# A change to a kernel

A Trainium2 kernel in raw Bass. Each change is traced through the code before it is run; then its result is given, and at the end why.

## The inputs

From the reference program:

~~~python
D_MODEL = 1024
BATCH = 1
SEQ = 1024
DEPTH = 2
DEC_BATCH = 1
DEC_SEQ = 32
PAST_LEN = 128
CHUNK = 64
N_META = 16
HEAD_DIM = 64
N_HEADS = 8
N_KV_HEADS = 2
N_GROUPS = N_HEADS // N_KV_HEADS
IDX_HEADS = 4
IDX_DIM = 64
ROT_DIM = HEAD_DIM // 4
ROPE_THETA = 500000.0
CONV_DIM = D_MODEL // 2
CONV_WIDTH = 3
D_FF = 4 * D_MODEL
TOPK_MAX = 256
Q_BLOCK = 128
EPS = 1e-6
Q_COLS = N_HEADS * HEAD_DIM
KV_COLS = N_KV_HEADS * HEAD_DIM
END_Q = Q_COLS
END_K = END_Q + KV_COLS
END_V = END_K + KV_COLS
END_IQ = END_V + IDX_HEADS * IDX_DIM
END_IK = END_IQ + IDX_DIM
END_IW = END_IK + IDX_HEADS
END_CB = END_IW + CONV_DIM
END_CC = END_CB + CONV_DIM
END_CX = END_CC + CONV_DIM
END_GA = END_CX + D_MODEL
D_IN = END_GA + D_MODEL
kernel_name = "hybrid_dsa_shortconv_stream_step"
_drawn_inputs = setup_inputs
def setup_inputs(seed: int = 0) -> dict:
    key = jax.random.key(seed)
    ks = jax.random.split(key, 16)
    f32 = jnp.float32
    def nrm(k, shape, scale):
        return jax.random.normal(k, shape, f32) * scale
    return {
        "x_prompt": nrm(ks[0], (BATCH, SEQ, D_MODEL), 1.0),
        "x_sample": nrm(ks[1], (DEC_BATCH, DEC_SEQ, D_MODEL), 1.0),
        "cache_k": nrm(ks[2], (DEPTH, DEC_BATCH, PAST_LEN, N_KV_HEADS, HEAD_DIM), 1.0),
        "cache_v": nrm(ks[3], (DEPTH, DEC_BATCH, PAST_LEN, N_KV_HEADS, HEAD_DIM), 1.0),
        "cache_kidx": nrm(ks[4], (DEPTH, DEC_BATCH, PAST_LEN, IDX_DIM), 1.0),
        "state_conv": nrm(ks[5], (DEPTH, DEC_BATCH, CONV_WIDTH - 1, CONV_DIM), 1.0),
        "meta_tokens": nrm(ks[6], (N_META, D_MODEL), 1.0),
        "norm_gains": 1.0 + nrm(ks[7], (DEPTH, 4, D_MODEL), 0.05),
        "w_in": nrm(ks[8], (DEPTH, D_MODEL, D_IN), D_MODEL ** -0.5),
        "conv_w": nrm(ks[9], (DEPTH, CONV_WIDTH, CONV_DIM), CONV_WIDTH ** -0.5),
        "w_attn_out": nrm(ks[10], (DEPTH, Q_COLS, D_MODEL), Q_COLS ** -0.5),
        "w_conv_out": nrm(ks[11], (DEPTH, CONV_DIM, D_MODEL), CONV_DIM ** -0.5),
        "w_o": nrm(ks[12], (DEPTH, D_MODEL, D_MODEL), D_MODEL ** -0.5),
        "w_up": nrm(ks[13], (DEPTH, D_MODEL, D_FF), D_MODEL ** -0.5),
        "w_down": nrm(ks[14], (DEPTH, D_FF, D_MODEL), D_FF ** -0.5),
    }
def setup_inputs(seed=0):
    import zlib
    import numpy as np
    out = dict(_drawn_inputs(seed))
    spreads = {}
    factors = {}
    for name, (base, spread) in spreads.items():
        noise = np.random.default_rng([zlib.crc32(name.encode()), seed]).standard_normal(out[name].shape)
        drawn = base * np.exp(spread * noise) if base else spread * noise
        out[name] = __import__('jax').numpy.asarray(drawn.astype(out[name].dtype))
    for name, factor in factors.items():
        out[name] = (out[name] * factor).astype(out[name].dtype)
    return out
~~~

## The kernel

This version passes the check below. Parts that the changes do not touch are left out, as marked.

~~~python
import numpy as np
import concourse.bass as bass
from concourse import mybir
from contextlib import ExitStack
F32, F32R, U32, BF16 = mybir.dt.float32, mybir.dt.float32r, mybir.dt.uint32, mybir.dt.bfloat16
I32 = mybir.dt.int32
ALU, ACT, AX = mybir.AluOpType, mybir.ActivationFunctionType, mybir.AxisListType
P = 128
D_MODEL, SEQ, DEPTH, DEC_SEQ, PAST = 1024, 1024, 2, 32, 128
CHUNK, N_META, HD, NH, NKV, NIDX, ROT = 64, 16, 64, 8, 2, 4, 16
CONV, D_FF, TOPK_P, TOPK_S, EPS = 512, 4096, 256, 40, 1e-6
GROUP = NH // NKV
# ... lines 13 to 19 left out
QWL = [n // 8 * 2 for n in TL]
# ... lines 21 to 25 left out
SPECIAL = SEQ // P
MS = N_META + DEC_SEQ
ORDER = [SPECIAL] + list(range(SPECIAL))
ROWS = [P] * SPECIAL + [MS]
# ... lines 30 to 75 left out
EXT = [N_META + P * (i + 1) for i in range(SPECIAL)] + [MS + PAST]
# ... lines 77 to 95 left out
def key_tiles(t):
    if t == SPECIAL:
        return [(0, SEQ, MS, SPECIAL), (MS, PAST0, PAST, SPECIAL + 1)]
    return [(N_META + P * j, P * j, P, j) for j in range(t + 1)] + [(0, META0, N_META, SPECIAL)]
# ... lines 100 to 106 left out
MT_AT = (DEC_SEQ, 0, 64)
NST = MT_AT[2] + N_META
NGRP = 9 * NKV
# ... lines 110 to 138 left out
def build(nc, d):
    ctx = ExitStack()
    with ctx:
        names = set()
        def sem(name):
            assert name not in names
            names.add(name)
            return ctx.enter_context(nc.semaphore(name))
# ... lines 147 to 157 left out
        def at(name, shape, dt, offset):
            return nc.alloc_sbuf_tensor_at(name, shape, dt, offset=offset)
# ... lines 160 to 165 left out
        r_q = region(10 * 256 * 4 + 2 * NCOL * 4)
        r_w = region(4 * 1024 * 4)
        X = at("X", [P, KT, T], F32, r_x)
# ... lines 169 to 178 left out
        def area(p, ra, rh):
# ... lines 180 to 186 left out
            return (put("WQ", [P, KT, 2, QC], F32R, ra),
# ... lines 188 to 202 left out
                    put("PA", [P, 2 * GROUP, LONG], F32, rk + 12288),
                    put("O2", [P, 2, 2, P], F32, rk + 12288 + 2 * GROUP * LONG * 4),
# ... lines 205 to 214 left out
        assert len(AREA[0][UNIT_SK]) == 8
        PB = at("PB", [P, GROUP, LONG], F32, r_x)
        assert GROUP * LONG <= SC_COLS
        def prob(PA, i, g):
            return PA[:, i % 3 * GROUP + g, :] if i % 3 < 2 else PB[:, g, :]
        V = at("V", [P, 10, NKV * HD], F32, r_q)
        IK = at("IK", [P, 2, NCOL], F32R, r_q + 10 * 256 * 4)
        SQ = at("SQ", [P, 2, T], F32, r_q)
        SS = at("SS", [P, T], F32, r_q + 2 * ROW)
        RS = at("RS", [P, T], F32, r_q + 3 * ROW)
        W = at("W", [P, 2, 2, KT, P], F32R, r_w)
        WF = ([at("WF%d" % i, [P, 2, HALF, P], F32R, r_w + 4096 * i) for i in range(4)]
              + [at("WF%d" % (4 + i), [P, 2, HALF, P], F32R, r_x + (o * T * 4 + 31) // 32 * 32) for i, o in enumerate((0, 1, 3))])
        WS = {f: at("WS%d" % f, [P, 2, HALF, P], F32, r_w + 4096 * f) for f in (2, 3)}
        S4F = at("S4F", [P, HALF, P], F32, r_x + (2 * T * 4 + 31) // 32 * 32)
        TB = [at("TB%d" % i, [P, HWM], F32, r_x + ((4 + i) * T * 4 + 31) // 32 * 32) for i in range(4)]
        DW = [at("DW%d" % i, [P, 2, UNITK, P], F32R, o)
              for i, o in enumerate((r_w, r_w + 2 * UCOLS * 4, r_q + 3 * ROW, r_q))]
        M1 = at("M1", [P, HWM], F32, r_q + 2 * ROW)
        U2 = at("U2", [P, HWM], F32, r_q + 2 * ROW + HWM * 4)
        U3 = at("U3", [P, HWM], F32, r_q + 4 * ROW)
        assert 2 * HWM * 4 <= ROW and 4 * ROW + HWM * 4 <= 10 * 256 * 4 + 2 * NCOL * 4
# ... lines 237 to 240 left out
        assert 3 * QC * 4 <= NBLK * P * 4 + 4384
        R0 = at("R0", [P, EXT[7]], F32, r_e)
        KH = at("KH", [P, 4, P], F32R, r_w + NBLK * P * 4 + 4384)
        assert NBLK * P * 4 + 4384 + 2048 <= 16384 and QC * 4 <= 4384 and EXT[7] <= QC
        r_m = r_x + SC_COLS * 4
        R1 = at("R1", [P, EXT[7]], F32, r_m)
        QH = at("QH", [P, NH, P], F32R, r_m + 4160)
        PR = at("PR", [P, 3, PAST], F32, r_q + 4 * NKV * HD * 4)
        assert 4160 + 4096 <= MB_COLS * 2 and 3 * PAST <= 4 * NKV * HD
# ... lines 250 to 263 stand in the diff
        RAW = own("RAW", [P, 2, QC], F32)
        DR = [RAW[:, 0, 0:UCOLS], RAW[:, 1, 0:UCOLS], at("DR2", [P, UCOLS], F32, r_q + 2 * ROW)[:, :],
              at("DR3", [P, UCOLS], F32, r_w + 4 * UCOLS * 4)[:, :]]
        assert 2 * UCOLS * 4 <= 2 * ROW and UCOLS * 4 <= ROW and 5 * UCOLS * 4 <= 16384
        assert 3 * ROW + 2 * UCOLS * 4 <= 10 * 256 * 4 + 2 * NCOL * 4
# ... lines 269 to 273 left out
        CST = own("CST", [P, sum(CONST_COLS.values())], F32)
# ... lines 275 to 287 left out
        LEAST = own("LEAST", [P, 3 * GROUP], F32)
        TAIL = own("TAIL", [P, GROUP], F32)
        DEN = own("DEN", [P, 3 * GROUP], F32)
        RDEN = own("RDEN", [P, 3 * GROUP], F32)
# ... lines 292 to 294 left out
        PS = ctx.enter_context(nc.psum_tensor("PS", [P, 8, 512], F32))
        def bank(b, n=3, l=0):
            return PS[:, b:b + n, 0:CWL[l]]
        def ch(ap):
            return ap.rearrange("p (c n) -> p c n", c=NCH)
        flat = PS[:, :, :].rearrange("p b n -> p (b n)")
# ... lines 301 to 325 left out
        mt_clear, vm_made, mt_hi, mt_made = sem("mt_clear"), sem("vm_made"), sem("mt_hi"), sem("mt_made")
# ... lines 327 to 330 left out
        cc_drained, conv_drained, conv_step = sem("cc_drained"), sem("conv_drained"), sem("conv_step")
        conv_hi, conv_lo, conv_out = sem("conv_hi"), sem("conv_lo"), sem("conv_out")
        conv_tap = sem("conv_tap")
        qs_in, ks_in = [sem("qs_in0"), sem("qs_in1"), sem("qs_in2")], [sem("ks_in%d" % i) for i in range(len(KEY_PARTS))]
        logit_done, masked, tail_masked = sem("logit_done"), sem("masked"), sem("tail_masked")
# ... lines 336 to 341 stand in the diff
        item_done, item_drained = sem("item_done"), sem("item_drained")
        sqc_made, sqc_added, sqd_made, sqd_added = (
            sem("sqc_made"), sem("sqc_added"), sem("sqd_made"), sem("sqd_added"))
        sumc_done, meanc_made, stdc_done, rsc_step, dnc_made, rsc_bcast, rsc_copied = (
            sem("sumc_done"), sem("meanc_made"), sem("stdc_done"), sem("rsc_step"), sem("dnc_made"),
# ... lines 347 to 364 left out
        N_TOP = {SPECIAL: TOPK_S // 8 * 2, 1: (EXT[1] - TOPK_P) // 8 * 2 + 3}
        N_TOPK = 8 + sum(N_TOP.values()) + 8 * 7 + 1 + len(SEARCHED) * (BITS + 1) + 4 + 2 * BITS
# ... lines 367 to 371 left out
        def slot(l, i):
            return PS[:, 2 * (i % 4):2 * (i % 4) + 2, 0:QWL[l]]
# ... lines 374 to 385 left out
            return l * len(SUMMED) + SUMMED.index(n) + 1
        STEPS = [(a, kv, kt) for a in range(9) for kv in range(NKV) for kt in range(len(key_tiles(ORDER[a])))]
        NU = len(STEPS)
        def rows_at(u):
# ... lines 390 to 395 stand in the diff
        block = ctx.enter_context(nc.Block())
        @block.sync
        def _(sp):
            sp.dma_start(X[:, 4:KT, side(0)], d["xT"][:, 4:KT, side(0)]).then_inc(x_in[0], 16)
            sp.dma_start(CST[:, :], d["consts"]).then_inc(inputs_in, 16)
            sp.wait_ge(x_in[0], 32)
            for l in range(DEPTH):
                for k in range(KT):
# ... lines 404 to 406 left out
                    if l == 0 and 2 <= k < 5:
                        sp.dma_start(RX[:, k - 2, :], d["w_qkv"][k]).then_inc(rx_in[k - 2], 16)
                        continue
                    if l == 0 and k == 5:
                        sp.dma_start(V[:, 9, :], d["past_v"][0]).then_inc(past_in, 16)
# ... lines 412 to 423 left out
                for n in range(NUNIT):
# ... lines 425 to 427 left out
                    elif n < 2:
                        sp.wait_ge(raw_split, l * NRAW + KT + S_DOWN + 2)
                    elif n == 2:
# ... lines 431 to 460 left out
        def _(g_):
# ... lines 462 to 464 left out
            def split(hi, lo, raw, count):
                one = ones[:, 0:1].broadcast_to(list(raw.shape))
                g_.tensor_tensor(hi, raw, one, ALU.mult).then_inc(hi_split, 1)
                g_.wait_ge(hi_split, count)
                g_.tensor_tensor(lo, raw, hi.bitcast(F32), ALU.subtract).then_inc(raw_split, 1)
            def wq_lo(l, k):
                WQ = AREA[l][0]
                g_.wait_ge(wq_hi, l * KT + k + 1)
                g_.tensor_tensor(WQ[:, k, 1, :], raw_q(l, k), WQ[:, k, 0, :].bitcast(F32), ALU.subtract)\
                  .then_inc(raw_split, 1)
            def edge_add(l, i, j):
# ... lines 476 to 481 left out
                else:
                    g_.wait_ge(sqe_added, n)
                    g_.tensor_tensor(S0[:, :], SQE[:, j % 2, :], S0[:, :], ALU.add).then_inc(sqe_added, 1)
            for k in range(KT):
                wq_lo(0, k)
            for l in range(DEPTH):
                (WQ, A, ALO, CU, CY, CB, CC, GS, WR, SQC, SQD, DNC, H, HN, KS, QS, PA, O2, WD, FB, FL, SK, TT, TF, WE) = AREA[l]
# ... lines 489 to 494 left out
                for s in range(2):
# ... lines 496 to 498 left out
                        g_.wait_ge(ks_stored, (l + 1) * 9 * 16)
                        g_.wait_ge(cache_out, (l + 1) * 9 * 16)
                    g_.wait_ge(raw_in[s], (l * (NRAW // 2) + KT // 2 + 2) * 16)
                    split(W[:, s, 0, :, :].rearrange("p k n -> p (k n)"),
# ... lines 503 to 509 stand in the diff
                            g_.wait_ge(raw_in[s], (l * (NRAW // 2) + KT // 2 + g + 1) * 16)
                            g_.wait_ge(slab_done, l * NDONE + g * 2 + s - 1 - other)
                            split(W[:, s, 0, :, :].rearrange("p k n -> p (k n)"),
                                  W[:, s, 1, :, :].rearrange("p k n -> p (k n)"),
                                  RAW[:, s, 0:KT * P], l * NSPLIT + g * 2 + s + 1 - before)
                split_slabs(2, S_WO // 2)
                for j in range(KT + 2):
                    i = S_WO + j
                    g_.wait_ge(raw_in[i % 2], (l * (NRAW // 2) + KT // 2 + i // 2 + 1) * 16)
                    if j == 0:
                        g_.wait_ge(slab_done, l * NDONE + S_WO - 1)
                        hi, lo = W[:, 0, 0, :, :], W[:, 0, 1, :, :]
                    elif j < KT:
                        g_.wait_ge(slab_done, l * NDONE + S_WO)
                        hi, lo = WR[:, j - 1, 0, :, :], WR[:, j - 1, 1, :, :]
                    else:
                        g_.wait_ge(item_done, l * len(ITEMS) + NCH)
                        g_.wait_ge(slab_done, l * NDONE + S_WO)
                        hi, lo = W[:, j - KT, 0, :, :], W[:, j - KT, 1, :, :]
                    split(hi.rearrange("p k n -> p (k n)"), lo.rearrange("p k n -> p (k n)"),
                          RAW[:, i % 2, 0:KT * P], l * NSPLIT + i + 1)
                for c in range(NCH):
                    for j in range(KT):
# ... lines 533 to 539 left out
                        else:
                            g_.wait_ge(sqd_added, i)
                            g_.tensor_tensor(ss, SQD[:, j % 2, 0:CWL[l]], ss, ALU.add).then_inc(sqd_added, 1)
# ... lines 543 to 545 left out
                def forms(g, first=False):
                    n = l * NSTR + g
                    i = (l * (NRAW // 2) + KT // 2 + (S_UP + NPLAIN) // 2 + g + 1) * 16
                    def lo(f, value, done):
                        g_.wait_ge(form_hi, n * NPROD + f + 1)
                        g_.tensor_tensor(WF[f][:, 1, :, :], value, WF[f][:, 0, :, :].bitcast(F32), ALU.subtract)\
# ... lines 552 to 554 left out
                    g_.tensor_tensor(S1F[:, :, :], a21, a22, ALU.add).then_inc(sum_made, 1)
                    lo(0, a11, form_made)
# ... lines 557 to 561 left out
                    g_.tensor_tensor(WS[2][:, 1, :, :], S1F[:, :, :], a11, ALU.subtract).then_inc(sum_made, 1)
# ... lines 563 to 566 left out
                    g_.tensor_tensor(S4F[:, :, :], a12, WS[2][:, 1, :, :], ALU.subtract).then_inc(sum_made, 1)
# ... lines 568 to 570 left out
                    g_.tensor_tensor(WS[3][:, 1, :, :], a21, a11, ALU.subtract).then_inc(sum_made, 1)
# ... lines 572 to 581 left out
                for n in range(NUNIT):
                    hi, lo = (DW[n % 4][:, w, :, :].rearrange("p k n -> p (k n)") for w in range(2))
                    g_.wait_ge(unit_hi, l * NUNIT + n + 1)
                    g_.tensor_tensor(lo, unit_value(l, n), hi.bitcast(F32), ALU.subtract).then_inc(unit_lo, 1)
                for j in range(KT):
                    i = S_DOWN + j
                    g_.wait_ge(raw_in[i % 2], (l * (NRAW // 2) + KT // 2 + i // 2 + 1) * 16)
                    if j == 0:
                        g_.wait_ge(unit_done, (l + 1) * NUNIT - 2)
                        hi, lo = W[:, 0, 0, :, :], W[:, 0, 1, :, :]
                    else:
                        g_.wait_ge(unit_done, (l + 1) * NUNIT)
                        hi, lo = WD[:, j - 1, 0, :, :], WD[:, j - 1, 1, :, :]
# ... lines 595 to 604 left out
                else:
                    g_.wait_ge(xt_edge[2], DEPTH * 16)
                    for j in TAIL_ROWS:
                        x = X[:, j, side(2, l)]
                        g_.wait_ge(edge_scaled, (l * NCH + 2) * KT + j + 1)
                        g_.tensor_tensor(x, x, XR[:, j, 0:CWL[l]], ALU.add).then_inc(x_tail, 1)
        @block.tensor
        def _(pe):
# ... lines 613 to 679 left out
            for l in range(DEPTH):
# ... lines 681 to 830 left out
                def logits(i, g):
                    a, kv = divmod(i, NKV)
                    t = ORDER[a]
                    m, k = ROWS[t], ROW_NO[i, g]
                    if kv == 0 and (i, g - 1) not in ROW_NO:
                        if a != 2 and a < 4:
                            part = (a + 1) // 2
                            pe.wait_ge(ks_in[part], (l + 1) * (32 if part == 1 else 16))
                        pe.wait_ge(qs_in[a % 3], (l * 3 + a // 3 + 1) * 16)
                    if k >= 2:
                        before, q = ROW_UNITS[k - 2]
                        if q < 0:
                            pe.wait_ge(tail_masked, (l * NKV + before % NKV + 1) * GROUP)
                        else:
                            pe.wait_ge(masked, (l * NGRP + before) * GROUP + q + 1)
                    c0 = 1024 * (k % 2) + SHIFT[t]
                    if g < 0:
                        units = [(q, N_META * q, 0, N_META) for q in range(GROUP)]
                    else:
                        units = [(g, dst, key, w) for dst, key, w in row_pieces(t)]
                    for q, dst, key, w in units:
                        for x in range(2):
                            last = nc.tensor.matmul(flat[0:m, c0 + dst:c0 + dst + w],
                                                    QS[:, a % 3, GROUP * kv + q, 0:m],
                                                    KS[:, 2 * kv + x, key:key + w],
                                                    start=(x == 0), stop=(x == 1))
                    last.then_inc(logit_done, 1)
                def turn_p(u):
                    a, kv, kt = STEPS[u]
                    t, i = ORDER[a], NKV * a + kv
                    m = ROWS[t]
                    dst, _, w, _ = key_tiles(t)[kt]
                    if u >= 2:
                        pe.wait_ge(pt_made, l * NU + u - 1)
                    if w == N_META:
                        pe.wait_ge(mt_made, (l * (NGRP - NKV) + i - NKV + 1) * 2)
                    for g in range(GROUP):
                        if kt == 0:
                            pe.wait_ge(p_ready, (l * NGRP + i) * GROUP + g + 1)
                        if w == N_META:
                            last = nc.tensor.transpose(PS[0:NST, 4 + u % 2, g * m:(g + 1) * m],
                                                       MT[0:m, i % 2, g, :].bitcast(F32), cst["ident"][0:m, 0:m])
                        else:
                            last = nc.tensor.transpose(PS[0:w, 4 + u % 2, g * m:(g + 1) * m],
                                                       prob(PA, i, g)[0:m, dst:dst + w], cst["ident"][0:m, 0:m])
                    last.then_inc(turned_p, 1)
                def values(u):
                    a, kv, kt = STEPS[u]
                    t = ORDER[a]
                    m = ROWS[t]
                    _, _, w, vt = key_tiles(t)[kt]
                    pe.wait_ge(pt_made, l * NU + u + 1)
# ... lines 883 to 904 stand in the diff
                        pe.wait_ge(masked, (l + 1) * NGRP * GROUP)
                        slab_in(l, S_MERGE + g * 2 + s)
                        pe.wait_ge(merge_drained, l * NMERGE + g * 2 + s + 1)
                        slab(l, g, s, 3, A, range(4, 8), signal=False, cw=CWL[l])
                        pe.wait_ge(o_hi, (l + 1) * 18)
                        pe.wait_ge(o_lo, (l + 1) * 18)
# ... lines 911 to 922 left out
                for n, (j, c) in enumerate(ITEMS):
                    if j == 0:
                        continue
# ... lines 926 to 1102 left out
        def _(act):
            def copy(out, in_):
                return nc.scalar.activation(out, in_, ACT.Copy)
# ... lines 1106 to 1127 left out
            def h_rows(l, i, js):
                H, HN = AREA[l][12:14]
                for j in js:
                    act.wait_ge(hn_made, (l * NCH + i) * KT + j + 1)
                    copy(H[:, 0, j, side(i)], HN[:, j, side(i)]).then_inc(hq_hi, 1)
            def wq_high(l, ks):
                for k in ks:
# ... lines 1135 to 1141 left out
                    copy(AREA[l][0][:, k, 0, :], raw_q(l, k)).then_inc(wq_hi, 1)
            def past(l):
# ... lines 1144 to 1147 left out
                act.dma_start(V[:, 9, :], d["past_v"][l:l + 1].rearrange("a p x n -> p (a x n)")).then_inc(past_in, 16)
                act.dma_start(PR[:, :, :], d["past_k"][l:l + 1].rearrange("a p x n -> p (a x) n")).then_inc(past_in, 16)
            def past_split(l):
                act.wait_ge(past_in, (l + 1) * 32)
                copy(IK[:, 0, KEY0 + PAST0:NCOL], PR[:, 0, :]).then_inc(past_hi, 1)
                copy(KH[:, 0:4:2, :], PR[:, 1:3, :]).then_inc(past_hi, 1)
            act.dma_start(X[:, 0:4, side(0)], d["xT"][:, 0:4, side(0)]).then_inc(x_in[0], 16)
            act.wait_ge(inputs_in, 16)
            copy(identr[:], cst["ident"][:]).then_inc(consts_ready, 1)
# ... lines 1157 to 1175 left out
            for l in range(DEPTH):
# ... lines 1177 to 1188 left out
                def copy_out(n):
# ... lines 1190 to 1197 left out
                    for b in range(3):
                        act.wait_ge(proj_done, nn * 3 + b + 1)
                        copy(SB[0:m, b * QG:(b + 1) * QG], PS[0:m, b, 0:QG]).then_inc(sb_copied, 1)
# ... lines 1201 to 1207 left out
                def stage(n):
# ... lines 1209 to 1216 left out
                    copy(ST[0:m, 0:12, 0:HD],
                         SB[0:m, 0:C_IK].rearrange("p (h c) -> p h c", c=HD)).then_inc(st_hi, 1)
                    for half in range(2):
                        copy(ST[0:m, 12:18:2, half * HD:(half + 1) * HD],
                             SB[0:m, C_IK:C_V].rearrange("p (h c) -> p h c", c=HD)).then_inc(st_hi, 1)
# ... lines 1222 to 1232 left out
                def cc_copy(j):
# ... lines 1234 to 1236 left out
                    copy(ch(CC[:, :]), bank(conv_bank(3 * j))).then_inc(cc_drained, 1)
# ... lines 1238 to 1253 left out
                for n, t in enumerate(ORDER):
# ... lines 1255 to 1279 left out
                    copy(KH[:, :, 0:m], PS[:, 3, :].rearrange("p (h n) -> p h n", h=4)[:, :, 0:m])\
# ... lines 1281 to 1290 left out
                def conv_hi_copy(j):
                    act.wait_ge(conv_drained, l * 8 + 2 * j + 2)
                    copy(A[:, 0, 4 + j, :], CB[:, :]).then_inc(conv_hi, 1)
# ... lines 1294 to 1300 left out
                def gate(g, s, rows):
# ... lines 1302 to 1306 left out
                    act.dma_start(rows, GS[:, s, 0:TL[l]]).then_inc(gates_stored[s], 16)
                def q_load(a):
                    m = ROWS[ORDER[a]]
                    act.dma_start(QS[:, a % 3, :, 0:m].bitcast(F32), d["qs_keep"][ORDER[a], :, :, 0:m])\
# ... lines 1311 to 1325 left out
                k_load(0)
                act.wait_ge(half_h, l * 2 + 2)
                q_load(0)
                k_load(1)
                gate(NGATE // 2 - 1, 1, d["gates"][NGATE - 1, :, 0:TL[l]])
# ... lines 1331 to 1336 stand in the diff
                    act.wait_ge(o_made, (l * 18 + i + 1) * 2)
                    copy(A[:, 0, 2 * kv:2 * kv + 2, t * P:t * P + m], O2[:, i % 2, :, 0:m]).then_inc(o_hi, 1)
                def exponent(i, g):
                    t, c = ORDER[i // NKV], i % 3 * GROUP + g
                    m, row = ROWS[t], prob(PA, i, g)[0:ROWS[t], 0:EXT[t]]
                    act.wait_ge(masked, (l * NGRP + i) * GROUP + g + 1)
                    nc.scalar.activation(row, row, ACT.Exp, bias=LEAST[0:m, c:c + 1], scale=-1.0,
                                         accum_out=DEN[0:m, c:c + 1]).then_inc(exp_done, 1)
                for g in range(GROUP):
                    exponent(0, g)
                behind = [(1, g) for g in range(GROUP)]
                i = 0
                for u, (a, kv, kt) in enumerate(STEPS):
                    t = ORDER[a]
                    m, w = ROWS[t], key_tiles(t)[kt][2]
# ... lines 1352 to 1369 stand in the diff
                def gate_load(i, s):
                    for buf, i0 in ((GA, 0), (GB, 8)):
                        act.dma_start(buf[:, s, 0:TL[l]], d["gates"][bass.ds(i0 + i, 1), :, 0:TL[l]]
                                      .rearrange("a p c -> p (a c)")).then_inc(gate_in[s], 16)
                def merge_tile(g, s, more):
                    n = l * NMERGE + g * 2 + s
                    act.wait_ge(merge_step, n + 1)
                    copy(H[:, 0, bass.ds(g * 2 + s, 1), 0:TL[l]].rearrange("p a n -> p (a n)"), MM[:, s, 0:TL[l]])\
# ... lines 1378 to 1382 left out
                act.wait_ge(pv_done, (l + 1) * NU)
# ... lines 1384 to 1389 left out
                for s in range(2):
                    n = l * NMERGE + NMERGE - 2 + s
                    act.wait_ge(merge_step, n + 1)
                    copy(H[:, 0, NMERGE - 2 + s, 0:TL[l]], MM[:, s, 0:TL[l]]).then_inc(m_hi, 1)
                def wo_item(n):
# ... lines 1395 to 1398 left out
                    nc.scalar.activation(SQC[:, n % 3, 0:CWL[l]], PS[:, n % 6, 0:CWL[l]], ACT.Square).then_inc(sqc_made, 1)
                    copy(X[:, j, c * CWL[l]:(c + 1) * CWL[l]], PS[:, n % 6, 0:CWL[l]]).then_inc(item_drained, 1)
# ... lines 1401 to 1404 left out
                def std_c(e):
                    mean_root(mid_no(l, e), PS[0:PIECE, 6, e * 3:e * 3 + 3])
                def rs_c(e):
                    c = EVENTS[e][1]
                    act.wait_ge(rsc_bcast, mid_no(l, e) + 1)
                    copy(RS[:, c * CWL[l]:(c + 1) * CWL[l]], PS[:, 7, 0:CWL[l]]).then_inc(rsc_copied, 1)
# ... lines 1411 to 1458 left out
                def t_high(i):
                    hw = 2 * QWL[l]
                    for k in range(HALF):
# ... lines 1462 to 1465 left out
                        copy(TT[:, i, 0, k, 0:hw], TF[:, i, 1, k, 0:hw]).then_inc(t_hi, 1)
# ... lines 1467 to 1485 left out
                def form_high(g, f, first=False):
# ... lines 1487 to 1498 left out
                    copy(WF[f][:, 0, :, :], value[f]).then_inc(form_hi, 1)
# ... lines 1500 to 1529 left out
                def form_first_high(kk):
                    k, cols = first_slot(l, kk)
                    if kk < NFORM - 1:
                        act.wait_ge(f_in[kk // HALF], (l * 7 + 1) * 16)
                        copy(H[:, 0, k, cols], HN[:, k, cols]).then_inc(f_hi, 1)
                    else:
                        act.wait_ge(up_sq, (l + 1) * NSQ - 3)
                        copy(H[:, 0, k, cols], SQ[:, 0, quad(l, 0)]).then_inc(f_hi, 1)
# ... lines 1538 to 1550 left out
                def form_highs(q, kks):
                    for kk in kks:
                        act.wait_ge(f_in[kk // HALF], (l * 7 + q + 1) * 16)
                        copy(FB[q % 2][:, 0, kk, 0:2 * QWL[l]], FL[q % 2][:, kk, 0:2 * QWL[l]]).then_inc(f_hi, 1)
                def unit_high(n):
# ... lines 1556 to 1570 left out
                    copy(DW[n % 4][:, 0, :, :].rearrange("p k n -> p (k n)"), unit_value(l, n)).then_inc(unit_hi, 1)
# ... lines 1572 to 1578 left out
                def a_high(j):
                    act.wait_ge(a_in[j // HALF], (l + 1) * 16)
                    copy(A[:, 0, j, 0:4 * QWL[l]], ALO[:, j, 0:4 * QWL[l]]).then_inc(a_hi, 1)
# ... lines 1582 to 1602 left out
                with act.Fori(0, GFORM) as g:
                    def rows(r_):
# ... lines 1605 to 1672 left out
                def down_square(m):
# ... lines 1674 to 1678 left out
                    nc.scalar.activation(PS[:, 4 + m % 2, 0:CWL[l]], X[:, j, side(i, l)], ACT.Square).then_inc(dsq_made, 1)
# ... lines 1680 to 1732 left out
        def _(dve):
            V_ = nc.vector
            def newton(q, dn):
# ... lines 1736 to 1742 left out
                V_.scalar_tensor_tensor(s, s, 0.5, r, ALU.mult, ALU.add).then_inc(rsc_step, 1)
# ... lines 1744 to 1752 left out
            def edge_add(l, i, j):
# ... lines 1754 to 1759 left out
                else:
                    dve.wait_ge(sqe_added, n)
                    V_.tensor_tensor(S0[:, :], S0[:, :], SQE[:, j % 2, :], ALU.add).then_inc(sqe_added, 1)
# ... lines 1763 to 1781 left out
            def hn_rows(l, i, js):
                H, HN = AREA[l][12:14]
                dve.wait_ge(rsc_bcast, edge_no(l, 0, i) + 1)
                def lo(j):
                    dve.wait_ge(hq_hi, (l * NCH + i) * KT + j + 1)
                    V_.tensor_tensor(H[:, 1, j, side(i)], HN[:, j, side(i)], H[:, 0, j, side(i)].bitcast(F32),
                                     ALU.subtract).then_inc(hq_lo, 1)
                for j in js:
                    V_.scalar_tensor_tensor(HN[:, j, side(i)], X[:, j, side(i)], cst["gain"][:, l * 32 + j:l * 32 + j + 1],
                                            PS[:, 7 if i == 2 else 6, 0:CW], ALU.mult, ALU.mult).then_inc(hn_made, 1)
# ... lines 1792 to 1796 left out
            def past_low(l):
                dve.wait_ge(past_hi, (l + 1) * 2)
                V_.tensor_tensor(IK[:, 1, KEY0 + PAST0:NCOL], PR[:, 0, :], IK[:, 0, KEY0 + PAST0:NCOL].bitcast(F32),
                                 ALU.subtract).then_inc(past_lo, 1)
                V_.tensor_tensor(KH[:, 1:4:2, :], PR[:, 1:3, :], KH[:, 0:4:2, :].bitcast(F32),
                                 ALU.subtract).then_inc(past_lo, 1)
            def add_item(l, n):
# ... lines 1804 to 1808 left out
                else:
                    if n != NCH:
                        dve.wait_ge(sqc_added, l * len(ITEMS) + n)
                    V_.tensor_tensor(ss, ss, SQC[:, n % 3, 0:CWL[l]], ALU.add).then_inc(sqc_added, 1)
            def inv_rms_c(l, e):
                newton(mid_no(l, e), DNC[0:PIECE, e % 2, :, :])
            def mid_rows(l, c, js):
# ... lines 1816 to 1819 left out
                def lo(j):
                    dve.wait_ge(h2_hi, i + j + 1)
                    V_.scalar_tensor_tensor(H[:, 1, j, cols], X[:, j, cols],
                                            cst["gain"][:, l * 32 + 16 + j:l * 32 + 17 + j],
                                            H[:, 0, j, cols].bitcast(F32), ALU.mult, ALU.subtract).then_inc(h2_lo, 1)
                for j in js:
# ... lines 1826 to 1831 left out
                    V_.tensor_tensor(X[:, j, cols], X[:, j, cols], HN[:, j, cols], ALU.add).then_inc(x_mid, 1)
# ... lines 1833 to 1846 left out
            for l in range(DEPTH):
                (WQ, A, ALO, CU, CY, CB, CC, GS, WR, SQC, SQD, DNC, H, HN, KS, QS, PA, O2, WD, FB, FL, SK, TT, TF, WE) = AREA[l]
                def rotate(n):
# ... lines 1850 to 1866 left out
                    V_.tensor_tensor(heads[:, :, 0:ROT], RT[0:m, 0, :, :], RT[0:m, 1, :, :],
                                     ALU.add).then_inc(roped, 1)
                def lo_parts(n):
# ... lines 1870 to 1874 left out
                    V_.tensor_tensor(ST[0:m, 0:12, HD:P], SB[0:m, 0:C_IK].rearrange("p (h c) -> p h c", c=HD),
                                     ST[0:m, 0:12, 0:HD].bitcast(F32), ALU.subtract).then_inc(st_lo, 1)
                    for half in range(2):
                        V_.tensor_tensor(ST[0:m, 13:18:2, half * HD:(half + 1) * HD],
                                         SB[0:m, C_IK:C_V].rearrange("p (h c) -> p h c", c=HD),
                                         ST[0:m, 12:18:2, 0:HD].bitcast(F32), ALU.subtract).then_inc(st_lo, 1)
                def add_scores(n, h):
# ... lines 1882 to 1893 left out
                    else:
                        dve.wait_ge(idx_added, l * 32 + 4 * j + h)
                        V_.scalar_tensor_tensor(row, src, w, row, ALU.mult, ALU.add).then_inc(idx_added, 1)
# ... lines 1897 to 1950 left out
                def conv_lo_part(j):
                    dve.wait_ge(conv_hi, l * 4 + j + 1)
                    V_.tensor_tensor(A[:, 1, 4 + j, :], CB[:, :], A[:, 0, 4 + j, :].bitcast(F32),
                                     ALU.subtract).then_inc(conv_lo, 1)
# ... lines 1955 to 1968 left out
                def kth_large(t, n):
                    m, e, copy = ROWS[t], EXT[t], RANK
# ... lines 1971 to 2048 left out
                kth_large(SPECIAL, TOPK_S)
# ... lines 2050 to 2055 left out
                for c, t in enumerate(RANKED):
                    make_mask(c, t)
                dve.wait_ge(mask0, (l + 1) * 2)
                assert k_[0] == N_TOPK, (k_[0], N_TOPK)
                def mask_row(i, g):
                    a = i // NKV
                    t, k = ORDER[a], ROW_NO[i, g]
                    m, c0, c = ROWS[t], 1024 * (k % 2) + SHIFT[t], i % 3 * GROUP + g
                    dve.wait_ge(logit_done, l * NROW + k + 1)
                    if i >= 3:
                        dve.wait_ge(turned_p, l * NU + ENDS[i - 3])
                    if g < 0:
                        for q in range(GROUP):
                            last = V_.tensor_tensor_reduce(
                                prob(PA, i, q)[0:m, 0:N_META], flat[0:m, c0 + N_META * q:c0 + N_META * (q + 1)],
                                MB[0:m, MB_OFF[t]:MB_OFF[t] + N_META], -HD ** -0.5, 3e38, ALU.add, ALU.min,
# ... lines 2072 to 2075 left out
                    lo, start = EXT[t] - w, 3e38
                    if lo:
                        dve.wait_ge(tail_masked, (l * NKV + i % NKV) * GROUP + g + 1)
                        start = TAIL[0:m, g:g + 1]
                    V_.tensor_tensor_reduce(prob(PA, i, g)[0:m, lo:lo + w], flat[0:m, c0:c0 + w],
                                            MB[0:m, MB_OFF[t] + lo:MB_OFF[t] + lo + w], -HD ** -0.5, start,
                                            ALU.add, ALU.min, LEAST[0:m, c:c + 1]).then_inc(masked, 1)
                def normalise(i, g):
                    t, c, n = ORDER[i // NKV], i % 3 * GROUP + g, (l * NGRP + i) * GROUP + g + 1
                    m, row_ = ROWS[t], prob(PA, i, g)[0:ROWS[t], 0:EXT[t]]
# ... lines 2086 to 2088 left out
                    V_.tensor_scalar(row_, row_, RDEN[0:m, c:c + 1], None, ALU.mult).then_inc(p_ready, 1)
                def outputs(i):
                    a, kv = divmod(i, NKV)
                    m = ROWS[ORDER[a]]
                    dve.wait_ge(pv_done, l * NU + ENDS[i])
# ... lines 2094 to 2099 stand in the diff
                def o_lo_part(i):
                    a, kv = divmod(i, NKV)
                    t, m = ORDER[a], ROWS[ORDER[a]]
                    dve.wait_ge(o_hi, l * 18 + i + 1)
                    V_.tensor_tensor(A[:, 1, 2 * kv:2 * kv + 2, t * P:t * P + m], O2[:, i % 2, :, 0:m],
                                     A[:, 0, 2 * kv:2 * kv + 2, t * P:t * P + m].bitcast(F32),
                                     ALU.subtract).then_inc(o_lo, 1)
                for g in range(GROUP):
                    mask_row(0, g)
                for g in range(GROUP):
                    mask_row(1, g)
                    normalise(0, g)
                dve.wait_ge(gates_stored[0], (l + 1) * 8 * 16 + 16)
                dve.wait_ge(gates_stored[1], (l + 1) * 8 * 16 + 16)
                V_.memset(A[:, :, 0:4, NTOK:T].bitcast(F32), 0.0).then_inc(pads_zero, 1)
                def meta_values():
# ... lines 2116 to 2125 stand in the diff
                    hi, again, lo = (slice(o, o + N_META) for o in MT_AT)
                    src = (PA[0:m, i % 3 * GROUP:(i % 3 + 1) * GROUP, 0:N_META] if i % 3 < 2
                           else PB[0:m, :, 0:N_META])
                    dve.wait_ge(p_ready, (l * NGRP + i + 1) * GROUP)
                    if i >= NKV + 2:
                        dve.wait_ge(turned_p, l * NU + ENDS[i - 2])
                    V_.tensor_copy(MT[0:m, i % 2, :, hi], src).then_inc(mt_hi, 1)
                    V_.tensor_copy(MT[0:m, i % 2, :, again], src).then_inc(mt_made, 1)
                    dve.wait_ge(mt_hi, n + 1)
                    V_.tensor_tensor(MT[0:m, i % 2, :, lo], src, MT[0:m, i % 2, :, hi].bitcast(F32), ALU.subtract)\
                        .then_inc(mt_made, 1)
                behind = [(1, g) for g in range(GROUP)]
                for u, (a, kv, kt) in enumerate(STEPS):
                    i, n, rows = NKV * a + kv, len(key_tiles(ORDER[a])), rows_at(u)
# ... lines 2140 to 2146 stand in the diff
                    behind = [(j, g) for j, g in rows if g >= 0]
                    if u == 0:
                        meta_values()
                    if kt == 0 and NKV <= i + 1 < NGRP:
                        meta_rows(i + 1)
                    if kt == min(2, n - 1) and i > 1:
                        o_lo_part(i - 2)
                outputs(9 * NKV - 1)
                o_lo_part(9 * NKV - 2)
                o_lo_part(9 * NKV - 1)
                with dve.Fori(0, NMERGE // 2) as g:
                    for s in range(2):
# ... lines 2159 to 2168 left out
                        V_.tensor_tensor(MM[:, s, 0:TL[l]], MA[:, 0:TL[l]], MBB[:, 0:TL[l]], ALU.add).then_inc(merge_step, 1)
                        dve.wait_ge(merge_step, n + 1)
                        dve.wait_ge(m_hi, n + 1)
                        V_.tensor_tensor(H[:, 1, bass.ds(g * 2 + s, 1), 0:TL[l]].rearrange("p a n -> p (a n)"),
                                         MM[:, s, 0:TL[l]],
                                         H[:, 0, bass.ds(g * 2 + s, 1), 0:TL[l]].bitcast(F32)
                                         .rearrange("p a n -> p (a n)"), ALU.subtract).then_inc(m_lo, 1)
# ... lines 2176 to 2193 left out
                def t_value(i, k):
                    hw = 2 * QWL[l]
                    t1, t2, to = (TF[:, j, 1, k, 0:hw] for j in (0, 1, i))
# ... lines 2197 to 2207 left out
                def t_low(i):
                    hw = 2 * QWL[l]
                    dve.wait_ge(t_hi, l * 16 + 4 * i + 4)
                    for k in range(HALF):
                        V_.tensor_tensor(TT[:, i, 1, k, 0:hw], TF[:, i, 1, k, 0:hw], TT[:, i, 0, k, 0:hw].bitcast(F32),
                                         ALU.subtract).then_inc(t_lo, 1)
# ... lines 2214 to 2238 left out
                def t_sums(g, i0, i1):
                    m, b = l * NFORM + g - GFORM, l * NSQ + NPLAIN + g * 4
                    for i in range(i0, i1):
                        one, two_ = ((SQ[:, 0, quad(l, 1)], SQ[:, 0, quad(l, 0)]), (SQ[:, 1, quad(l, 1)], TB[0][:, 0:2 * QWL[l]]),
# ... lines 2243 to 2247 left out
                        V_.tensor_tensor(TB[i][:, 0:2 * QWL[l]], one, two_, ALU.subtract).then_inc(t_made, 1)
                def first_low(kk):
                    k, cols = first_slot(l, kk)
                    dve.wait_ge(f_hi, l * 7 * NFORM + kk + 1)
                    V_.tensor_tensor(H[:, 1, k, cols], HN[:, k, cols] if kk < NFORM - 1 else SQ[:, 0, quad(l, 0)],
                                     H[:, 0, k, cols].bitcast(F32), ALU.subtract).then_inc(f_lo, 1)
                def products_out(g, b12, end=False):
# ... lines 2255 to 2279 left out
                    V_.tensor_tensor(slot(l, 1), slot(l, 1), part(M1), ALU.add).then_inc(up_step, 1)
                    scaled(0, 1, "s11")
                    product_done(2)
                    V_.tensor_tensor(part(U2), slot(l, 2), part(M1), ALU.add).then_inc(up_step, 1)
                    product_done(3)
                    made("u2")
                    V_.tensor_tensor(part(U3), slot(l, 3), part(U2), ALU.add).then_inc(up_step, 1)
                    lows(0, HALF)
                    product_done(4)
                    V_.tensor_tensor(part(M1), slot(l, 4), part(U2), ALU.add).then_inc(up_step, 1)
                    made("u3")
                    V_.tensor_tensor(slot(l, 4), slot(l, 4), part(U3), ALU.add).then_inc(up_step, 1)
# ... lines 2292 to 2295 left out
                    V_.tensor_tensor(slot(l, 5), slot(l, 5), part(M1), ALU.add).then_inc(up_step, 1)
# ... lines 2297 to 2299 left out
                    V_.tensor_tensor(slot(l, 6), slot(l, 6), part(U3), ALU.add).then_inc(up_step, 1)
# ... lines 2301 to 2321 left out
                def form_low(q, kks):
                    for kk in kks:
                        dve.wait_ge(f_hi, (l * 7 + q) * NFORM + kk + 1)
                        V_.tensor_tensor(FB[q % 2][:, 1, kk, 0:2 * QWL[l]], FL[q % 2][:, kk, 0:2 * QWL[l]],
                                         FB[q % 2][:, 0, kk, 0:2 * QWL[l]].bitcast(F32), ALU.subtract).then_inc(f_lo, 1)
                def a_low(j):
# ... lines 2328 to 2330 left out
                    V_.tensor_tensor(A[:, 1, j, 0:4 * QWL[l]], ALO[:, j, 0:4 * QWL[l]],
                                     A[:, 0, j, 0:4 * QWL[l]].bitcast(F32), ALU.subtract).then_inc(a_lo, 1)
                def quads_out(q, p):
# ... lines 2334 to 2344 left out
                    for r_, h in QUADS_OF[f]:
                        to = two(X[:, 2 * p + r_, quad(l, h)])
# ... lines 2347 to 2364 left out
                def down_add(n):
# ... lines 2366 to 2368 left out
                    V_.tensor_tensor(x, x, PS[:, n % 4, 0:CWL[l]], ALU.add).then_inc(ditem_drained, 1)
                def square_add(m):
# ... lines 2371 to 2377 left out
                    else:
                        dve.wait_ge(dsq_added, l * len(DOWNS) + m)
                        V_.tensor_tensor(acc, acc, sq, ALU.add).then_inc(dsq_added, 1)
# ... lines 2381 to 2443 left out
        both = _slab(np.concatenate([w_attn_out[l], w_conv_out[l]], 0))
# ... lines 2445 to 2488 left out
~~~

## The check

Each version is built for the chip and then run in the instruction-level simulator with its race detector on. The run must end, and the outputs must be finite and agree with the reference within bounds. A version can fail by a data race, a semaphore race, a deadlock, NaN or inf, wrong values, a read of memory that it has not written, or a refusal by the build. The simulator fills memory that was never written with NaN and refuses most reads of bytes that still belong to an earlier tile.

## Change 1, to the kernel above

~~~diff
--- before.py
+++ after.py
@@ -250,14 +250,14 @@
         PASS = at("PASS", [P, SC_COLS], BF16, r_q + 10 * 256 * 4)
         assert SC_COLS * 2 <= 2 * NKEY * 4
         RANK = at("RANK", [P, EXT[7]], F32, r_q + 10 * 256 * 4)
-        PT = at("PT", [P, 3, 512], F32, r_q + 10 * 256 * 4)
-        PTR = at("PTR", [P, 3, 512], F32R, r_q + 10 * 256 * 4)
+        PT = at("PT", [P, 4, 512], F32, r_q + 10 * 256 * 4)
+        PTR = at("PTR", [P, 4, 512], F32R, r_q + 10 * 256 * 4)
         r_f = r_q + 10 * NKV * HD * 4
         SQE = at("SQE", [P, 2, CW], F32, r_f)
         DND = at("DND", [P, 3, PIECE], F32, r_f + 2880)
         MT = at("MT", [P, 2, GROUP, NST], F32R, r_f)
-        VM = at("VM", [P, NKV * HD], F32R, r_f + 2 * GROUP * NST * 4)
-        assert 2 * GROUP * NST * 4 + NKV * HD * 4 <= 10 * (256 - NKV * HD) * 4
+        VM = at("VM", [P, 1 + NKV, NKV * HD], F32R, r_f + 2 * GROUP * NST * 4)
+        assert 2 * GROUP * NST * 4 + (1 + NKV) * NKV * HD * 4 <= 10 * (256 - NKV * HD) * 4
         S0 = at("S0", [P, CW], F32, r_q + 10 * 256 * 4 + 2048)
         S3 = [at("S3%d" % i, [P, CW], F32, r_q + 10 * 256 * 4 + i * NCOL * 4) for i in range(2)]
         assert 2880 + 3 * PIECE * 4 <= 10 * (256 - NKV * HD) * 4
@@ -336,6 +336,7 @@
         exp_done, rden_made, p_ready = sem("exp_done"), sem("rden_made"), sem("p_ready")
         turned_p, pt_made, pv_done = sem("turned_p"), sem("pt_made"), sem("pv_done")
         o_made, o_hi, o_lo = sem("o_made"), sem("o_hi"), sem("o_lo")
+        o_half = sem("o_half")
         pads_zero, mask0 = sem("pads_zero"), sem("mask0")
         gate_in = [sem("gate_in0"), sem("gate_in1")]
         half_done = sem("half_done")
@@ -390,6 +391,13 @@
             a, kv, kt = STEPS[u]
             n = len(key_tiles(ORDER[a]))
             return [(j, g) for j, g in ROW_UNITS if j == NKV * a + kv + 2 and min(max(g, 0), n - 1) == kt]
+        BATCHES = []
+        for _u, (_a, _kv, _kt) in enumerate(STEPS):
+            paired = _a >= 2 and _kt % 2 == 1 and key_tiles(ORDER[_a])[_kt][2] == P
+            if paired:
+                BATCHES[-1].append(_u)
+            else:
+                BATCHES.append([_u])
         ENDS = [u + 1 for u, (_, _, kt) in enumerate(STEPS) if u + 1 == NU or STEPS[u + 1][2] == 0]
         def raw_q(l, k):
             return RX[:, k - 2, :] if l == 0 and 2 <= k < 5 else RAW[:, k % 2, :]
@@ -503,7 +511,7 @@
                           W[:, s, 1, :, :].rearrange("p k n -> p (k n)"),
                           RAW[:, s, 0:KT * P], l * NSPLIT + 2 + s + 1)
                 g_.memset(MT[:, :, :, :].bitcast(F32), 0.0).then_inc(mt_clear, 1)
-                g_.memset(VM[:, :].bitcast(F32), 0.0).then_inc(mt_clear, 1)
+                g_.memset(VM[:, :, :].bitcast(F32), 0.0).then_inc(mt_clear, 1)
                 def split_slabs(g0, g1, other=0, before=0):
                     with g_.Fori(g0, g1) as g:
                         for s in range(2):
@@ -883,22 +891,29 @@
                     if kt == 0 and a > 0:
                         pe.wait_ge(o_made, (l * NGRP + NKV * (a - 1) + kv + 1) * 2)
                     if w == N_META:
-                        pe.wait_ge(vm_made, (l + 1) * 3)
-                        nc.tensor.matmul(PS[:, 6 + kv, 0:GROUP * m], VM[0:NST, :], PTR[0:NST, u % 3, 0:GROUP * m],
-                                         start=False, stop=True).then_inc(pv_done, 1)
+                        pe.wait_ge(vm_made, (l + 1) * 6)
+                        nc.tensor.matmul(PS[:, 6 + kv, 0:GROUP * m], VM[0:NST, 1 + kv if a >= 2 else 0, :],
+                                         PTR[0:NST, u % 4, 0:GROUP * m], start=False, stop=True).then_inc(pv_done, 1)
+                    elif a >= 2:
+                        h = kt % 2
+                        nc.tensor.matmul(PS[h * HD:(h + 1) * HD, 6 + kv, 0:GROUP * m], V[0:w, vt, kv * HD:(kv + 1) * HD],
+                                         PT[0:w, u % 4, 0:GROUP * m], start=(kt < 2), stop=False).then_inc(pv_done, 1)
                     else:
-                        nc.tensor.matmul(PS[:, 6 + kv, 0:GROUP * m], V[0:w, vt, :], PT[0:w, u % 3, 0:GROUP * m],
+                        nc.tensor.matmul(PS[:, 6 + kv, 0:GROUP * m], V[0:w, vt, :], PT[0:w, u % 4, 0:GROUP * m],
                                          start=(kt == 0), stop=(kt == len(key_tiles(t)) - 1)).then_inc(pv_done, 1)
                 for i, g in ROW_UNITS:
                     if i < 2:
                         logits(i, g)
                 turn_p(0)
-                for u in range(NU):
-                    for j, g in rows_at(u):
-                        logits(j, g)
-                    if u + 1 < NU:
-                        turn_p(u + 1)
-                    values(u)
+                for n, us in enumerate(BATCHES):
+                    for u in us:
+                        for j, g in rows_at(u):
+                            logits(j, g)
+                    if n + 1 < len(BATCHES):
+                        for u in BATCHES[n + 1]:
+                            turn_p(u)
+                    for u in us:
+                        values(u)
                 with pe.Fori(0, NMERGE // 2) as g:
                     for s in range(2):
                         pe.wait_ge(conv_lo, (l + 1) * 4)
@@ -1331,6 +1346,16 @@
                 q_load(1)
                 k_load(2)
                 q_load(2)
+                def half_of(kv, h, m):
+                    return PS[h * HD:(h + 1) * HD, 6 + kv, 0:GROUP * m].rearrange("p (g o m) -> p g o m", o=2, m=m)
+                def o_half_copy(i):
+                    a, kv = divmod(i, NKV)
+                    m = ROWS[ORDER[a]]
+                    act.wait_ge(pv_done, l * NU + ENDS[i])
+                    act.wait_ge(o_lo, l * 18 + i - 1)
+                    for odd in range(2):
+                        copy(O2[odd * HD:(odd + 1) * HD, i % 2, :, 0:m], half_of(kv, 1 - odd, m)[:, :, odd, :])\
+                            .then_inc(o_half, 1)
                 def o_hi_copy(i):
                     a, kv = divmod(i, NKV)
                     t, m = ORDER[a], ROWS[ORDER[a]]
@@ -1352,18 +1377,21 @@
                     if kv == 0 and kt == 0 and 0 < a < 7:
                         q_load(a + 2)
                     act.wait_ge(turned_p, l * NU + u + 1)
-                    if u >= 3:
-                        act.wait_ge(pv_done, l * NU + u - 2)
+                    if u >= 4:
+                        act.wait_ge(pv_done, l * NU + u - 3)
                     if w == N_META:
-                        copy(PTR[0:NST, u % 3, 0:GROUP * m], PS[0:NST, 4 + u % 2, 0:GROUP * m]).then_inc(pt_made, 1)
+                        copy(PTR[0:NST, u % 4, 0:GROUP * m], PS[0:NST, 4 + u % 2, 0:GROUP * m]).then_inc(pt_made, 1)
                     else:
-                        copy(PT[0:w, u % 3, 0:GROUP * m], PS[0:w, 4 + u % 2, 0:GROUP * m]).then_inc(pt_made, 1)
+                        copy(PT[0:w, u % 4, 0:GROUP * m], PS[0:w, 4 + u % 2, 0:GROUP * m]).then_inc(pt_made, 1)
+                    if kt == 1 and NKV * a + kv > 2 * NKV:
+                        o_half_copy(NKV * a + kv - 1)
                     for j, g in behind:
                         exponent(j, g)
                     behind = [(j, g) for j, g in rows_at(u) if g >= 0]
                     if i + 1 < len(ENDS) and u == ENDS[i + 1] + 1:
                         o_hi_copy(i)
                         i += 1
+                o_half_copy(NGRP - 1)
                 while i < 18:
                     o_hi_copy(i)
                     i += 1
@@ -2094,6 +2122,12 @@
                     if i > 1:
                         dve.wait_ge(o_lo, l * 18 + i - 1)
                     for odd in range(2):
+                        if a >= 2:
+                            dve.wait_ge(o_half, (l * (NGRP - 2 * NKV) + i - 2 * NKV) * 2 + odd + 1)
+                            o = PS[odd * HD:(odd + 1) * HD, 6 + kv, 0:GROUP * m].rearrange("p (g o m) -> p g o m", o=2, m=m)
+                            to = O2[odd * HD:(odd + 1) * HD, i % 2, :, 0:m]
+                            V_.tensor_tensor(to, to, o[:, :, odd, :], ALU.add).then_inc(o_made, 1)
+                            continue
                         o = PS[kv * HD:(kv + 1) * HD, 6 + kv, 0:GROUP * m].rearrange("p (g o m) -> p g o m", o=2, m=m)
                         V_.tensor_copy(O2[odd * HD:(odd + 1) * HD, i % 2, :, 0:m], o[:, :, odd, :])\
                             .then_inc(o_made, 1)
@@ -2116,10 +2150,14 @@
                     hi, lo, again = (slice(o, o + N_META) for o in MT_AT)
                     dve.wait_ge(mt_clear, (l + 1) * 2)
                     dve.wait_ge(v_put, l * 9 + 1)
-                    V_.tensor_copy(VM[hi, :], V[DEC_SEQ:MS, SPECIAL, :]).then_inc(vm_made, 1)
-                    V_.tensor_copy(VM[again, :], V[DEC_SEQ:MS, SPECIAL, :]).then_inc(vm_made, 1)
-                    dve.wait_ge(vm_made, l * 3 + 2)
-                    V_.tensor_tensor(VM[lo, :], V[DEC_SEQ:MS, SPECIAL, :], VM[hi, :].bitcast(F32), ALU.subtract)\
+                    one = V[DEC_SEQ:MS, SPECIAL, :]
+                    each = one.rearrange("p (v d) -> p v d", v=NKV)
+                    for rows in (hi, again):
+                        V_.tensor_copy(VM[rows, 0, :], one).then_inc(vm_made, 1)
+                        V_.tensor_copy(VM[rows, 1:1 + NKV, 0:HD], each).then_inc(vm_made, 1)
+                    dve.wait_ge(vm_made, l * 6 + 4)
+                    V_.tensor_tensor(VM[lo, 0, :], one, VM[hi, 0, :].bitcast(F32), ALU.subtract).then_inc(vm_made, 1)
+                    V_.tensor_tensor(VM[lo, 1:1 + NKV, 0:HD], each, VM[hi, 1:1 + NKV, 0:HD].bitcast(F32), ALU.subtract)\
                         .then_inc(vm_made, 1)
                 def meta_rows(i):
                     m, n = ROWS[ORDER[i // NKV]], l * (NGRP - NKV) + i - NKV
@@ -2140,7 +2178,7 @@
                     for x in range(max(len(rows), len(behind), 1)):
                         if x < len(rows):
                             mask_row(*rows[x])
-                        if x == 0 and kt == 0 and i:
+                        if x == 0 and kt == 1 and i:
                             outputs(i - 1)
                         if x < len(behind):
                             normalise(*behind[x])
~~~

### Trace

1. The diff, in order.
- PT and PTR grow from 3 to 4 slots of 2048 bytes. VM grows from one to three 128-column planes.
- A semaphore `o_half` is added.
- `BATCHES` pairs an odd full key tile with the tile before it, for a >= 2.
- The VM memset covers all planes.
- `values` with a >= 2 writes 64 partitions of bank 6+kv, selected by `kt % 2`. Meta steps use plane 1+kv.
- The PE loop runs by batch.
- ACT gains `o_half_copy`, and its PT reuse wait moves to u-3.
- DVE `outputs` adds into O2 for a >= 2 and moves to kt == 1.
- `vm_made` counts 6 per layer.

2. Space. PT needs 4*2048 = 8192 bytes in the area of 2*NCOL*4. IK holds 1024 + 48 + 128 = 1200 or more columns, so at least 9600 bytes: it fits. For r_f, MT takes 2*4*80*4 = 2560 and VM 3*128*4 = 1536. Together that is 4096 <= 5120, so the assert holds. DND at r_f+2880 now shares more bytes with VM. The Pool waits on `ks_stored` and `cache_out` for all nine tiles come before the memset, and those tiles were projected from the normalised rows that DND served. SS and RS lie over PT, but their work on wo items follows the PE's last value matmul. Some allocations are left out.

3. VM contents. In `meta_values`, hi = 32, lo = 0, again = 64. The two trips give four increments, matched by `dve.wait_ge(vm_made, l * 6 + 4)`. The subtractions make six, matched by `(l + 1) * 6`. Both subtraction inputs start at partition 32. Plane 1+kv has V's head in columns 0:64 and zeros from the memset in 64:128. MT rows hold p_hi at 32, p_hi at 0 and p_lo at 64, so the products are hi*hi, hi*lo and lo*hi. The meta product therefore goes to half 0 once, and zero goes to half 1.

4. Accumulation. At a = 2, t = 1: kt 0 and 1 are full, kt 2 is meta. Does `start=(kt < 2)` at kt 1 clear half 0's sum? The Trainium skill's PSUM page makes the zero region bank × written quadrants; half 1 is quadrants 2 and 3, so half 0 survives. For t = 7, kt 0,2,4,6 sum in half 0 and 1,3,5,7 in half 1, then meta adds over 128 partitions. Column starts 0 and 64 with M = 64 are legal, and these operands are F32. Numerically, O2's half `odd` becomes half(1-odd) plus half(odd), at head parity odd: the full sum.

5. Batches and slots. For a = 2 the batches are [kt0, kt1], [meta]; for t = 2 they are [0,1], [2], [meta], since kt 3 has w = 16. Suppose PE turns u+2, u+3 before values(u), values(u+1). `turn_p(u+3)` waits for `pt_made` through u+1. ACT's copy of u+1 needs values only through u-3, which were issued in an earlier iteration. Four slots suffice, and bank 4+u%2 is emptied before its next transpose.

6. Could logits for both members of a pair block? A row k needs row k-2 masked. Reaching DVE step u+1 needs normalise at step u, whose exponents need ACT's copy of u. That copy's transpose was issued in the previous batch iteration. At the first pair (i = 4), rows for i = 4 were masked during i = 2 and normalised by step (3,0), before PE turns (4,0). No cycle appears.

7. `outputs(i - 1)` at kt == 1 needs values through the end of i-1, issued while kt 0 and kt 1 of i were already turned. ACT at the same kt issues `o_half_copy(i-1)`, which needs o_lo of i-3, done at DVE kt 2 of i-1. `o_hi_copy(i-3)` ran at ACT kt 1 of i-1. PE's kt 0 wait for o_made of i-2 is met by DVE at kt 1 of i-1. The tail calls `o_half_copy(17)` before the remaining o_hi copies; its o_lo count 16 comes from `o_lo_part(15)` at (17, kt 2). Fourteen units per layer match `NGRP - 2 * NKV`. This closes the deadlock question.

8. O2 reuse. ACT's write to slot i%2 waits for o_lo of i-2, and that wait in turn covers o_hi of i-2. DVE's in-place add waits for the same half's copy. PE's next start waits for both adds, and with them both ACT reads. SBUF ordering is closed.

9. What orders ACT's and DVE's reads of bank 6+kv? Take i = 4, bank 6. ACT issues copy odd = 0 from `half_of(kv, 1 - odd, m)`: partitions 64:128, increment 1. Then copy odd = 1 reads partitions 0:64, increment 2. DVE at odd = 0 waits for `(0) * 2 + 0 + 1` = 1, then reads `PS[0:64, 6, ...]`. At value 1, ACT's second copy is just starting on partitions 0:64 of bank 6. DVE starts there too: same bank, same quadrants 0 and 1. Nothing orders these two reads; value 2 is awaited only at odd = 1.

10. Does a pair of reads matter? They read different columns (odd = 0 heads against odd = 1 heads), but the PSUM page says ScalarE and VectorE reads of one bank × quadrant at once raise a collision, disjoint columns included, and readers get wrong data. ACT's copy of 256 elements is not short beside the semaphore hop, so overlap occurs whenever DVE is already waiting at odd = 0. DVE's odd = 1 add waits for 2, so it is safe. In the version before, DVE alone read these banks. The pattern recurs for each unit with a >= 2.

11. Weighing. Shapes, sums, counts, slot reuse and progress all close. The remaining fault is the unordered ACT and DVE access to one bank and quadrant in step 9, likely to overlap at the first unit with a = 2. A detector that looks only for a write in the pair would let it through, so doubt stays. The forecast is a PSUM bank conflict, counted as a data race.

Verdict before the run: it fails with a data race (chance of passing: 42 in 100).

### Result

The version failed with a data race.

~~~text
PsumBankConflict: PSUM bank conflict (core 0): DVE READ(PS) and the earlier Activation READ(PS) both use PSUM bank 6, partitions 0-31, and nothing orders them: the earlier instruction is Activation instruction #323 and engine DVE is only synchronized with Activation instructions through #322.
Prior Instruction I-16565 : ACT Activation out=[dt.float32@O20_75_set+32768:[[512, 64], [1, 256]]] in=[dt.float32@PS_set+3200:[[4096, 64], [256, 2], [1, 128]], 0, 1, 0] func=ActivationFunctionType.Copy  update:S[o_half]++1
Current Instruction I-21929 : DVE TensorTensor wait:S[o_half]>=1 out=[dt.float32@O20_75_set:[[512, 64], [1, 256]]] in=[dt.float32@O20_75_set:[[512, 64], [1, 256]], dt.float32@PS_set+3072:[[4096, 64], [256, 2], [1, 128]]] op=AluOpType.add  update:S[o_made]++1
~~~

## Trying a fix

Step 9 found this fault. Bank 6, partitions 0-31, is its i = 4 case; Activation #323 is the `o_half_copy` read at `odd` = 1, while DVE's `o_half>=1` reaches only #322. DVE's first add must wait for both copies, hence `+ 2`.

~~~diff
--- before.py
+++ after.py
@@ -2124,5 +2124,5 @@
                     for odd in range(2):
                         if a >= 2:
-                            dve.wait_ge(o_half, (l * (NGRP - 2 * NKV) + i - 2 * NKV) * 2 + odd + 1)
+                            dve.wait_ge(o_half, (l * (NGRP - 2 * NKV) + i - 2 * NKV) * 2 + 2)
                             o = PS[odd * HD:(odd + 1) * HD, 6 + kv, 0:GROUP * m].rearrange("p (g o m) -> p g o m", o=2, m=m)
                             to = O2[odd * HD:(odd + 1) * HD, i % 2, :, 0:m]
~~~

Both ACT reads of bank 6+kv now finish before DVE's first read, and PE's next start already waits for both adds. The count stays within two increments per unit, and ACT has no wait between its two copies, so no cycle is added. The remaining risk is a second fault hidden behind this one, in the overlays of the fourth PT slot or in the half-bank sums; the printed waits appear to close both. Chance of passing: 84 in 100.

The patched version passed the check.

The pass confirms that one changed wait value orders the pair and that no second fault shows in the simulator; the patched version was not run on a chip. The patch cures the fault. It gives up only the overlap of DVE's first add with ACT's second copy, which was the conflict itself, and keeps the whole change.

## Why change 1 failed

The Trainium skill's PSUM page decides the case: a ScalarE read beside a VectorE read of one bank × quadrant is a collision, disjoint columns included. A wait that covers only the copy producing an operand is therefore too short where a later copy reads the same bank and quadrant, as the one with `odd` = 1 does here.

Before the change DVE alone drained these banks, so its queue order kept the reads apart.

By that page a chip would be harmed when the reads overlap: `PSUM_COLLISION` with status 1004, and mostly wrong data in the readers.

The trace in hindsight. The forecast was right, and step 9 decided it. Step 10 rightly held that differing columns do not help, and that the add with `odd` = 1 is covered by its wait for 2.

Step 2 rests partly on left-out allocations and on unprinted uses of DND, SS and RS.

The result settles the doubt in step 11 about a detector that looks only for writes: read against read is reported. The pass of the patched version supports the closures in steps 3 to 8 as far as the simulator checks them.

To carry over. When PSUM evacuation is split between ScalarE and VectorE, check for every pair of accesses by the two engines to one bank and quadrant, reads included, that one is ordered wholly before the other. A wait for the copy that produced an operand does not order a later read by the same engine.
